# A change to a kernel

A Trainium2 kernel in raw Bass. Each change is traced through the code before it is run; then its result is given, and at the end why.

## The inputs

From the reference program:

~~~python
D_MODEL = 2048
BATCH = 1
SEQ = 256
DEPTH = 1
BRANCH_WIDTH = 1024
N_BRANCHES = 3
BLOCK_Q = 128
NORM_EPS = 1e-6
DA_HEADS = 8
DA_HEAD_DIM = 64
DA_V_DIM = 2 * DA_HEAD_DIM
ML_HEADS = 4
ML_QK_DIM = 128
ML_V_DIM = 256
ML_CONV = 4
ML_CHUNK = 64
ML_QK_WIDTH = 2 * ML_HEADS * ML_QK_DIM
DSA_HEADS = 8
DSA_LATENT = 256
DSA_V_DIM = 128
IDX_HEADS = 16
IDX_DIM = 64
IDX_TOPK_MAX = 256
IN_SPLITS = (
    DA_HEADS * 2 * DA_HEAD_DIM,
    DA_HEADS * 2 * DA_HEAD_DIM,
    DA_HEADS * DA_V_DIM,
    BRANCH_WIDTH,
    ML_QK_WIDTH,
    ML_HEADS * ML_V_DIM,
    2 * ML_HEADS,
    BRANCH_WIDTH,
    BRANCH_WIDTH,
    DSA_HEADS * DSA_LATENT,
    DSA_LATENT,
    IDX_HEADS * IDX_DIM,
    IDX_DIM,
    IDX_HEADS,
    BRANCH_WIDTH,
    N_BRANCHES * D_MODEL,
)
N_IN = sum(IN_SPLITS)
kernel_name = "hybrid_diffattn_mlstm_dsa_gated"
_drawn_inputs = setup_inputs
def setup_inputs(seed: int = 0) -> dict:
    key = jax.random.key(seed)
    ks = jax.random.split(key, 16)
    nrm = jax.random.normal
    f32 = jnp.float32
    x = nrm(ks[0], (BATCH, SEQ, D_MODEL), f32)
    pre_norm_g = 1.0 + 0.02 * nrm(ks[1], (DEPTH, D_MODEL), f32)
    w_in = nrm(ks[2], (DEPTH, D_MODEL, N_IN), f32) * (D_MODEL ** -0.5)
    da_lambda = 0.1 * nrm(ks[3], (DEPTH, 4, DA_HEAD_DIM), f32)
    da_norm_g = 1.0 + 0.02 * nrm(ks[4], (DEPTH, DA_V_DIM), f32)
    ml_conv_w = nrm(ks[5], (DEPTH, ML_CONV, ML_QK_WIDTH), f32) * (ML_CONV ** -0.5)
    ml_conv_b = 0.02 * nrm(ks[6], (DEPTH, ML_QK_WIDTH), f32)
    base = jnp.stack([jnp.zeros((ML_HEADS,), f32), jnp.linspace(3.0, 6.0, ML_HEADS, dtype=f32)])
    ml_gate_b = base[None] + 0.1 * nrm(ks[7], (DEPTH, 2, ML_HEADS), f32)
    ml_norm_g = 1.0 + 0.02 * nrm(ks[8], (DEPTH, ML_V_DIM), f32)
    dsa_kv_norm_g = 1.0 + 0.02 * nrm(ks[9], (DEPTH, DSA_LATENT), f32)
    dsa_ik_norm_g = 1.0 + 0.02 * nrm(ks[10], (DEPTH, IDX_DIM), f32)
    dsa_w_uv = nrm(ks[11], (DEPTH, DSA_HEADS, DSA_LATENT, DSA_V_DIM), f32) * (DSA_LATENT ** -0.5)
    w_branch = nrm(ks[12], (DEPTH, N_BRANCHES, BRANCH_WIDTH, D_MODEL), f32) * (BRANCH_WIDTH ** -0.5)
    w_out = nrm(ks[13], (DEPTH, D_MODEL, D_MODEL), f32) * (D_MODEL ** -0.5)
    post_norm_g = 1.0 + 0.02 * nrm(ks[14], (DEPTH, D_MODEL), f32)
    return {"x": x, "pre_norm_g": pre_norm_g, "w_in": w_in, "da_lambda": da_lambda,
            "da_norm_g": da_norm_g, "ml_conv_w": ml_conv_w, "ml_conv_b": ml_conv_b,
            "ml_gate_b": ml_gate_b, "ml_norm_g": ml_norm_g, "dsa_kv_norm_g": dsa_kv_norm_g,
            "dsa_ik_norm_g": dsa_ik_norm_g, "dsa_w_uv": dsa_w_uv, "w_branch": w_branch,
            "w_out": w_out, "post_norm_g": post_norm_g}
def setup_inputs(seed=0):
    import zlib
    import numpy as np
    out = dict(_drawn_inputs(seed))
    spreads = {}
    factors = {'da_lambda': 8.0,
     'da_norm_g': 4.81,
     'ml_conv_b': 8.0,
     'ml_norm_g': 7.666,
     'dsa_kv_norm_g': 8.0,
     'dsa_ik_norm_g': 3.815,
     'post_norm_g': 3.942}
    for name, (base, spread) in spreads.items():
        noise = np.random.default_rng([zlib.crc32(name.encode()), seed]).standard_normal(out[name].shape)
        drawn = base * np.exp(spread * noise) if base else spread * noise
        out[name] = __import__('jax').numpy.asarray(drawn.astype(out[name].dtype))
    for name, factor in factors.items():
        out[name] = (out[name] * factor).astype(out[name].dtype)
    return out
~~~

## The kernel

This version passes the check below. Parts that the changes do not touch are left out, as marked.

~~~python
import math
from contextlib import ExitStack
import concourse.bass as bass
from concourse import mybir
F32 = mybir.dt.float32
F32R = mybir.dt.float32r
ALU = mybir.AluOpType
ACT = mybir.ActivationFunctionType
AX = mybir.AxisListType
P = 128
D_MODEL = 2048
SEQ = 256
TILES = SEQ // P
KT = D_MODEL // P
WIDTH = 1024
YT = WIDTH // P
BRANCHES = 3
# ... lines 18 to 20 left out
ML_HEADS, ML_QK, ML_V, ML_CONV = 4, 128, 256, 4
DSA_HEADS, DSA_LATENT, DSA_V = 8, 256, 128
IDX_HEADS, IDX_DIM, TOPK = 16, 64, SEQ // 4
# ... lines 24 to 33 left out
KV0, IK0, IW0, IF0, SMALL = 0, 256, 320, 336, 344
X_LOADS = 4
GROUP = 512
UNIT_KT = 2
RING = 4
# ... lines 39 to 44 stand in the diff
    def __init__(self, unit0, group0, turns, units, groups):
        self.unit0, self.group0, self.turns, self.units, self.groups = unit0, group0, turns, units, groups
    def unit(self, i, k):
        return i * self.units + (self.unit0 + k)
    def group(self, i, k):
        return i * self.groups + (self.group0 + k)
    def next(self, turns, units, groups):
        return Part(self.unit0 + self.turns * self.units, self.group0 + self.turns * self.groups,
                    turns, units, groups)
PS = Part(0, 0, 1, FULL_UNITS, 1)
PA = PS.next(4, 2 * FULL_UNITS, 2)
PB = PA.next(4, 2 * FULL_UNITS, 2)
PC = PB.next(4, 2 * FULL_UNITS, 2)
PAIR_UNITS = FULL_UNITS + HALF_UNITS
PP = [PC.next(4, PAIR_UNITS, 2)]
PP.append(PP[0].next(4, PAIR_UNITS, 2))
PP.append(PP[1].next(4, PAIR_UNITS, 2))
PO = PP[2].next(1, 4 * FULL_UNITS, 4)
# ... lines 63 to 73 left out
        self.engine, self.sem, self.base, self.k, self.per, self.i = engine, sem, 0, 0, 0, 0
    def enter(self, i, per):
        self.base, self.i, self.per, self.k = self.base + self.k, i, per, 0
    def leave(self, turns):
        assert self.k == self.per, (self.k, self.per)
        self.base, self.k, self.per, self.i = self.base + turns * self.per, 0, 0, 0
    def step(self, instruction):
        self.k += 1
        instruction.then_inc(self.sem, 1)
        self.engine.wait_ge(self.sem, self.i * self.per + (self.base + self.k))
def build(nc, x, pre_norm_g, w_in, da_lambda, da_norm_g, ml_conv_w, ml_conv_b, ml_gate_b, ml_norm_g,
          dsa_kv_norm_g, dsa_ik_norm_g, dsa_w_uv, w_branch, w_out, post_norm_g, out):
    with ExitStack() as ctx:
        def sb(name, shape, dt=F32):
            return ctx.enter_context(nc.sbuf_tensor(name, shape, dt))
        def sem(name):
            return ctx.enter_context(nc.semaphore(name))
        xhi = sb("xhi", [P, KT, SEQ], F32R)
        xlo = sb("xlo", [P, KT, SEQ], F32R)
# ... lines 93 to 95 left out
        area0 = sb("area0", [P, TILES, 4096])
# ... lines 97 to 101 left out
        small = sb("small", [P, TILES, SMALL])
        ident = sb("ident", [P, P])
        causal = sb("causal", [P, 3 * P])
# ... lines 105 to 109 left out
        da_g = sb("da_g", [P, DA_V])
        ml_g = sb("ml_g", [P, ML_V])
# ... lines 112 to 118 stand in the diff
        da_negmax_c = tiny[:, 16:20]
        da_sum_c = tiny[:, 20:24]
# ... lines 121 to 127 left out
        acol = tiny[:, 80:88].rearrange("p (t h) -> p t h", t=TILES)
        guard = tiny[:, 88:96].rearrange("p (t h) -> p t h", t=TILES)
# ... lines 130 to 135 stand in the diff
        def view(base, at, *shape):
            n = 1
            for s in shape:
                n *= s
            flat = base[:, at:at + n]
            if len(shape) == 2:
                return flat.rearrange("p (a b) -> p a b", a=shape[0])
            if len(shape) == 3:
                return flat.rearrange("p (a b c) -> p a b c", a=shape[0], b=shape[1])
            return flat
        early = mixed[:, :, :].rearrange("p t n -> p (t n)")
        x_sb = mixed
        turned = area0[:, :, :].rearrange("p t n -> p (t n)")[:, 0:KT * SEQ].rearrange("p (k s) -> p k s", k=KT)
# ... lines 149 to 171 left out
        row_a, row_b, row_c, row_negM = (scratch[0:ML_HEADS, 1794 + SEQ * n:1794 + SEQ * (n + 1)] for n in range(4))
        row_one = scratch[0:ML_HEADS, 1280:1280 + SEQ]
        ik2 = view(scratch, 2818, TILES, 2 * IDX_DIM)
        ya_blk = sb("ya_blk", [P, TILES, 256])
        w_uv = area1[:, 0, 0:2048].rearrange("p (h c v) -> p h c v", h=DSA_HEADS, c=2)
# ... lines 177 to 188 stand in the diff
        dsa_s = view(scratch, 1664, 3 * P)
# ... lines 190 to 193 left out
        stream = [[ctx.enter_context(nc.psum_tensor(f"stream{g}{t}", [P, GROUP], F32)) for t in range(TILES)]
# ... lines 195 to 200 stand in the diff
        raw_landed = [sem(f"raw_landed{n}") for n in range(RING)]
# ... lines 202 to 206 left out
        units_done = sem("units_done")
        banks_free = sem("banks_free")
# ... lines 209 to 212 left out
        rstdx_ready, x_turned, h_ready = sem("rstdx_ready"), sem("x_turned"), sem("h_ready")
        xhi_ready, xlo_ready = sem("xhi_ready"), sem("xlo_ready")
        lam_sum_ready, lam_exp_ready = sem("lam_sum_ready"), sem("lam_exp_ready")
# ... lines 216 to 221 stand in the diff
        da_tz, da_pool = sem("da_tz"), sem("da_pool")
# ... lines 223 to 228 left out
        ml_toz, ml_gated = sem("ml_toz"), sem("ml_gated")
# ... lines 230 to 236 stand in the diff
        dsa_logits, dsa_negmax, dsa_exp = sem("dsa_logits"), sem("dsa_negmax"), sem("dsa_exp")
# ... lines 238 to 240 left out
        merged_psum, merged_hi, merged_lo = sem("merged_psum"), sem("merged_hi"), sem("merged_lo")
# ... lines 242 to 252 left out
        def _(sp):
# ... lines 254 to 262 left out
            def load_small(u):
                slot = u % RING
                if u >= RING:
                    sp.wait_ge(wlo_ready, u - RING + 1)
                for at, col, n in ((KV0, COL_DSA_KV, DSA_LATENT), (IK0, COL_IK, IDX_DIM + IDX_HEADS),
                                   (IF0, COL_ML_IF, 2 * ML_HEADS)):
                    sp.dma_start(raw[:, slot, :, at:at + n],
                                 w_in_d[:, UNIT_KT * u:UNIT_KT * (u + 1), col:col + n]
                                 ).then_inc(raw_landed[slot], 16)
            sp.dma_start(rows[0:32, :], ml_conv_w[0].rearrange("j (b d) -> (j b) d", d=P)).then_inc(rows_landed, 16)
            sp.dma_start(rows[32:40, :], ml_conv_b[0].rearrange("(b d) -> b d", d=P)).then_inc(rows_landed, 16)
            sp.dma_start(rows[40:56, :], pre_norm_g[0].rearrange("(b d) -> b d", d=P)).then_inc(rows_landed, 16)
# ... lines 275 to 282 stand in the diff
                sp.dma_start(to, of.partition_broadcast(P)).then_inc(consts_landed, 16)
# ... lines 284 to 319 left out
        def _(pool):
# ... lines 321 to 340 left out
            pool.wait_ge(banks_free, 4 + 2 * PB.group0)
            pool.wait_ge(consts_landed, 6 * 16)
            with pool.Fori(0, PB.turns) as i:
                for s in range(2):
# ... lines 345 to 351 stand in the diff
            pool.wait_ge(banks_free, 4 + 2 * PC.group0)
            pool.wait_ge(rows_copied, 4)
            conv_cols = cols[:, 0:40].rearrange("p (j a h) -> p a h j", a=2, h=ML_HEADS)
            with pool.Fori(0, PC.turns) as i:
# ... lines 356 to 374 left out
                                        ALU.mult).then_inc(ml_E_ready, 1)
# ... lines 376 to 390 stand in the diff
                    h = i * 2 + s
                    pool.wait_ge(units_done, PP[1].unit(i, 6 * s))
# ... lines 393 to 401 left out
        def _(act):
            def round_unit(part, i, k):
                n = k + AHEAD
                slot = (part.unit0 + n) % RING
                width = SMALL if part is PS and n < FULL_UNITS else GROUP
                act.wait_ge(raw_landed[slot], landed_count(part, i, n))
                if part.unit0 + n >= RING:
                    act.wait_ge(units_done, part.unit(i, n) - RING + 1)
                nc.scalar.activation(whi[:, slot, :, 0:width], raw[:, slot, :, 0:width], ACT.Copy
                                     ).then_inc(whi_ready, 1)
            def take_group(part, i, k_end, bank_pair, to, width=GROUP):
                act.wait_ge(units_done, part.unit(i, k_end))
                for t in range(TILES):
                    nc.scalar.activation(to[t], stream[bank_pair][t][:, 0:width], ACT.Copy, scale=rstdx[:, t:t + 1]
                                         ).then_inc(banks_free, 1)
            act.wait_ge(cols_turned, 1)
            nc.scalar.activation(cols[:, :], M[0][:, 0:56], ACT.Copy).then_inc(cols_ready, 1)
            for b in range(8):
# ... lines 420 to 427 stand in the diff
            act.wait_ge(msx_ready, 1)
# ... lines 429 to 431 left out
            act.wait_ge(rstdx_ready, 2)
# ... lines 433 to 438 stand in the diff
                for g in range(2):
# ... lines 440 to 443 left out
            act.wait_ge(prep_turned, 1)
# ... lines 445 to 454 stand in the diff
                for s in range(2):
# ... lines 456 to 468 stand in the diff
                                    nc.scalar.activation(da_s[:, c, a:a + n], da_s[:, c, a:a + n], ACT.Exp,
                                                         bias=da_negmax_c[:, 2 * t + c:2 * t + c + 1],
# ... lines 471 to 518 left out
            def gates(part, i, n0):
                act.wait_ge(units_done, part.unit(i, FULL_UNITS))
                act.wait_ge(prod_ready, i * 2 + (2 * n0 + 2))
                for t in range(TILES):
# ... lines 523 to 541 stand in the diff
# ... lines 542 to 576 left out
            with act.Fori(0, PP[2].turns) as i:
                for v in range(PAIR_UNITS):
                    round_unit(PP[2], i, v)
                    if v == FULL_UNITS - 1:
# ... lines 581 to 594 stand in the diff
                    nc.scalar.activation(out_sb[:, t, g * GROUP:(g + 1) * GROUP], pair[t][:, :], ACT.Copy
# ... lines 596 to 599 left out
        def _(dve):
            steps = Steps(dve, dve_step)
            def split_unit(part, i, k):
                n = k + AHEAD
                slot = (part.unit0 + n) % RING
                width = SMALL if part is PS and n < FULL_UNITS else GROUP
                dve.wait_ge(whi_ready, part.unit(i, n) + 1)
                nc.vector.tensor_tensor(wlo[:, slot, :, 0:width], raw[:, slot, :, 0:width],
                                        whi[:, slot, :, 0:width].bitcast(F32), ALU.subtract).then_inc(wlo_ready, 1)
            nc.vector.memset(spare[0], 0.0).then_inc(banks_free, 4)
            nc.vector.memset(spare[1], 0.0).then_inc(da_o_out, 1)
            nc.vector.memset(spare[2], 0.0).then_inc(ml_h_ready, 2)
            nc.vector.memset(spare[3], 0.0).then_inc(ml_gated, 1)
            nc.vector.memset(spare[4], 0.0).then_inc(ylo_ready, 1)
            nc.vector.memset(spare[5], 0.0).then_inc(idx_added, 1)
            nc.vector.memset(spare[6], 0.0).then_inc(dsa_y, 1)
            nc.vector.memset(spare[7], 0.0).then_inc(gate_tanh, 2)
            nc.vector.memset(spare[8], 0.0).then_inc(prod_ready, 2)
            steps.step(nc.vector.memset(one, 1.0))
            dve.wait_ge(cols_ready, 1)
# ... lines 620 to 629 stand in the diff
            dve.wait_ge(stdx_ready, 1)
# ... lines 631 to 633 left out
# ... lines 634 to 639 stand in the diff
                nc.vector.tensor_reduce(lam2[:, n:n + 1], lam_in[:, 2 * n, :], AX.X, ALU.add).then_inc(lam_sum_ready, 1)
# ... lines 641 to 647 stand in the diff
                                               small[:, :, KV0:KV0 + DSA_LATENT], ALU.mult))
# ... lines 649 to 657 left out
            for t in range(TILES):
                nc.vector.scalar_tensor_tensor(c_sb[:, t, :], small[:, t, KV0:KV0 + DSA_LATENT], rstdkv[:, t:t + 1],
                                               kv_g[:, :], ALU.mult, ALU.mult).then_inc(kv_normed, 1)
                for n in range(2):
                    nc.vector.scalar_tensor_tensor(ik2[:, t, n * IDX_DIM:(n + 1) * IDX_DIM],
                                                   small[:, t, IK0:IK0 + IDX_DIM], rstdkv[:, 2 + t:3 + t],
# ... lines 664 to 683 stand in the diff
            nc.vector.tensor_tensor(row_c, row_c, row_b, ALU.add).then_inc(row_ready, 1)
            dve.wait_ge(masks_ready, 5)
            with dve.Fori(0, PB.turns) as i:
                steps.enter(i, 2 * 8)
                for s in range(2):
# ... lines 689 to 701 stand in the diff
                                                                          DA_DIM ** -0.5, causal[:, :], ALU.mult,
                                                                          ALU.add))
# ... lines 704 to 710 stand in the diff
# ... lines 711 to 812 left out
            def gate_branch(part, i, n0):
                dve.wait_ge(units_done, part.unit(i, PAIR_UNITS))
                dve.wait_ge(gate_tanh, i * 2 + (2 * n0 + 4))
                for t in range(TILES):
                    columns = mixed[:, t, bass.ds(i * GROUP, GROUP)]
                    nc.vector.scalar_tensor_tensor(prod[:, t, :] if n0 else columns, sig[:, t, :], 1.0,
                                                   stream[(part.group0 + 1) % 2][t][:, :], ALU.add, ALU.mult
                                                   ).then_inc(prod_ready, 1)
                if n0:
# ... lines 822 to 835 stand in the diff
                            dve.wait_ge(idx_added, p * 4 + (2 * e + 1))
                            for t, a, n in ((0, 0, P), (1, P, 2 * P)):
                                nc.vector.scalar_tensor_tensor(idx_acc[:, a:a + n], idx_relu[:, e, a:a + n],
# ... lines 839 to 844 stand in the diff
                    dve.wait_ge(yhi_ready, 4 + 4 * n + b + 1)
                    nc.vector.tensor_tensor(ylo[:, 2 * b:2 * b + 2, :], M[b][:, :].rearrange("p (k s) -> p k s", k=2),
# ... lines 847 to 865 stand in the diff
# ... lines 866 to 887 left out
# ... lines 888 to 904 stand in the diff
            dve.wait_ge(out_ss, TILES * ROW_OUT)
            steps.step(nc.vector.tensor_reduce(rstdo, sso, AX.X, ALU.add))
            nc.vector.tensor_scalar(rstdo, rstdo, 1.0 / D_MODEL, EPS, ALU.mult, ALU.add).then_inc(out_ms, 1)
# ... lines 908 to 917 left out
        def _(pe):
            def multiply(part, i, k, u, units, bank_pair, left_hi, left_lo, width=GROUP):
# ... lines 920 to 931 left out
                last.then_inc(units_done, 1)
            def open_banks(part, i, k):
                pe.wait_ge(banks_free, i * (2 * part.groups) + (2 * (part.group0 + k) + 2))
# ... lines 935 to 961 stand in the diff
# ... lines 962 to 972 left out
            with pe.Fori(0, PB.turns) as i:
                for s in range(2):
                    h = i * 2 + s
# ... lines 976 to 990 stand in the diff
# ... lines 991 to 996 left out
                        if u == 5:
                            pe.wait_ge(da_attn, h * 2 + 2)
                            for b in range(3):
                                last = nc.tensor.transpose(M[3][:, b * P:(b + 1) * P], da_a[:, b * P:(b + 1) * P],
# ... lines 1001 to 1006 stand in the diff
# ... lines 1007 to 1054 left out
            def gate_units(part, i, v, n0):
                if v == 0:
                    pe.wait_ge(gate_tanh, i * 2 + (2 * n0 + 2))
                multiply(part, i, v, v, FULL_UNITS, part.group0 % 2, xhi, xlo)
            def branch_units(part, i, v, n0, ylo_count):
                if v == FULL_UNITS:
                    pe.wait_ge(prod_ready, i * 2 + (2 * n0 + 2))
                    pe.wait_ge(banks_free, 4 + 2 * PP[0].group0)
                    pe.wait_ge(ylo_ready, ylo_count)
                multiply(part, i, v, v - FULL_UNITS, HALF_UNITS, (part.group0 + 1) % 2, yhi, ylo)
            def turn_y(area):
                for b in range(4):
                    for j in range(2):
                        for t in range(TILES):
                            kt = 2 * b + j
                            last = nc.tensor.transpose(M[b][:, j * SEQ + t * P:j * SEQ + (t + 1) * P],
                                                       area[:, t, 3 * WIDTH + kt * P:3 * WIDTH + (kt + 1) * P],
# ... lines 1072 to 1097 stand in the diff
                for v in range(PAIR_UNITS):
# ... lines 1099 to 1148 left out
            with pe.Fori(0, PP[2].turns) as i:
                for v in range(PAIR_UNITS):
                    if v < FULL_UNITS:
# ... lines 1152 to 1177 stand in the diff
    import numpy as np
# ... lines 1179 to 1190 left out
~~~

## The check

Each version is built for the chip and then run in the instruction-level simulator with its race detector on. The run must end, and the outputs must be finite and agree with the reference within bounds. A version can fail by a data race, a semaphore race, a deadlock, NaN or inf, wrong values, a read of memory that it has not written, or a refusal by the build. The simulator fills memory that was never written with NaN and refuses most reads of bytes that still belong to an earlier tile.

## Change 1, to the kernel above

~~~diff
--- before.py
+++ after.py
@@ -39,6 +39,7 @@
 AHEAD = 4
 FULL_UNITS = KT // UNIT_KT
 HALF_UNITS = YT // UNIT_KT
+IDX_TURNS = 2
 MASKED = -1e38
 TAKEN = -3e38
 class Part:
@@ -112,7 +113,7 @@
         kv_g = sb("kv_g", [P, DSA_LATENT])
         ik_g = sb("ik_g", [P, IDX_DIM])
         gate_b = sb("gate_b", [P, 2 * ML_HEADS])
-        tiny = sb("tiny", [P, 160])
+        tiny = sb("tiny", [P, 168])
         ssx, rstdx, half_rstdx = tiny[:, 0:2], tiny[:, 2:4], tiny[:, 154:156]
         sskv, rstdkv = tiny[:, 4:8], tiny[:, 8:12]
         neglam, lam2 = tiny[:, 12:13], tiny[:, 14:16]
@@ -130,6 +131,7 @@
         iw_pair = tiny[:, 96:100].rearrange("p (t e) -> p t e", t=TILES)
         top8 = tiny[:, 100:116].rearrange("p (t e) -> p t e", t=TILES)
         gate_in = tiny[:, 116:132].rearrange("p (t e) -> p t e", t=TILES)
+        forget_t = tiny[:, 156:164].rearrange("p (t h) -> p t h", t=TILES)
         conv_h = tiny[:, 132:142].rearrange("p (a j) -> p a j", a=2)
         one = tiny[:, 142:143]
         spare = [tiny[:, 143 + n:144 + n] for n in range(10)]
@@ -177,12 +179,12 @@
         sig = view(area1[:, 1, :], 0, TILES, GROUP)
         prod = view(area1[:, 1, :], 1024, TILES, GROUP)
         room0, room1 = area1[:, 0, 2048:3072], area1[:, 1, 2048:3072]
-        iq_sb = view(room0, 0, TILES, P)
+        iq_sb = ya_blk[:, :, 0:P]
         iqT = view(room0, 256, SEQ)
         idx_acc = view(scratch, 2560, 3 * P)
         select = view(scratch, 1280, 3 * P)
         idx_relu = view(room1, 0, 2, 3 * P)
-        dsa_q = view(room0, 0, TILES, DSA_LATENT)
+        dsa_q = ya_blk[:, :, :]
         dsa_qT = view(room0, 512, 2, SEQ)
         dsa_obT = view(room1, 0, 2, SEQ)
         dsa_pT = view(room1, 512, 3 * P)
@@ -195,6 +197,9 @@
                   for g in range(2)]
         M = [ctx.enter_context(nc.psum_tensor(f"mixer{n}", [P, GROUP], F32)) for n in range(4)]
         banks = [stream[0][0], stream[0][1], stream[1][0], stream[1][1], *M]
+        merge_banks = M + stream[PP[2].group0 % 2] + M[0:2]
+        def out_pair(g):
+            return (PO.group0 + 1 + g) % 2
         x_landed = [sem(f"x_landed{n}") for n in range(X_LOADS)]
         rows_landed = sem("rows_landed")
         consts_landed = sem("consts_landed")
@@ -216,6 +221,7 @@
         kv_ms_ready, kv_std_ready, kv_normed = sem("kv_ms_ready"), sem("kv_std_ready"), sem("kv_normed")
         prep_turned, prep_copied = sem("prep_turned"), sem("prep_copied")
         row_ready, row_act = sem("row_ready"), sem("row_act")
+        da_v_fetched = sem("da_v_fetched")
         da_fetched, da_qkT_psum, da_qkT_ready = sem("da_fetched"), sem("da_qkT_psum"), sem("da_qkT_ready")
         da_scores, da_negmax, da_exp, da_attn = sem("da_scores"), sem("da_negmax"), sem("da_exp"), sem("da_attn")
         da_aT_psum, da_aT_ready, da_av, da_o_out = sem("da_aT_psum"), sem("da_aT_ready"), sem("da_av"), sem("da_o_out")
@@ -230,7 +236,8 @@
         ml_ms, ml_std, yb_ready = sem("ml_ms"), sem("ml_std"), sem("yb_ready")
         ya_fetched, ya_psum = sem("ya_fetched"), sem("ya_psum")
         y_psum, yhi_ready, ylo_ready = sem("y_psum"), sem("yhi_ready"), sem("ylo_ready")
-        gate_tanh, prod_ready, merged, iw_fetched = sem("gate_tanh"), sem("prod_ready"), sem("merged"), sem("iw_fetched")
+        gate_tanh, prod_ready, mixed_added, iw_fetched = (sem("gate_tanh"), sem("prod_ready"), sem("mixed_added"),
+                                                          sem("iw_fetched"))
         idx_fetched, idx_T_psum, iqT_ready = sem("idx_fetched"), sem("idx_T_psum"), sem("iqT_ready")
         idx_scores, idx_relu_ready, idx_added = sem("idx_scores"), sem("idx_relu_ready"), sem("idx_added")
         dsa_fetched, dsa_T_psum, dsa_qT_ready = sem("dsa_fetched"), sem("dsa_T_psum"), sem("dsa_qT_ready")
@@ -275,8 +282,7 @@
             for n in range(X_LOADS):
                 part_of_x = slice(n * D_MODEL // X_LOADS, (n + 1) * D_MODEL // X_LOADS)
                 sp.dma_start(x_sb[:, :, part_of_x], x_d[:, :, part_of_x]).then_inc(x_landed[n], 16)
-            for u in range(RING):
-                load_small(u)
+                load_small(n)
             for to, of in ((lam_in[:, :, :].rearrange("p a b -> p (a b)"), da_lambda[0].rearrange("a b -> (a b)")),
                            (da_g[:, :], da_norm_g[0]), (ml_g[:, :], ml_norm_g[0]), (kv_g[:, :], dsa_kv_norm_g[0]),
                            (ik_g[:, :], dsa_ik_norm_g[0]), (gate_b[:, :], ml_gate_b[0].rearrange("a b -> (a b)"))):
@@ -345,7 +351,8 @@
                     h = i * 2 + s
                     pool.wait_ge(units_done, PB.unit(i, s * FULL_UNITS))
                     for n, to in enumerate((da_q, da_k, da_v)):
-                        nc.gpsimd.tensor_copy(to, area0[:, :, bass.ds(h * P + n * WIDTH, P)]).then_inc(da_fetched, 1)
+                        nc.gpsimd.tensor_copy(to, area0[:, :, bass.ds(h * P + n * WIDTH, P)]
+                                              ).then_inc(da_v_fetched if n == 2 else da_fetched, 1)
                     pool.wait_ge(da_o_out, h + 2)
                     nc.gpsimd.tensor_tensor(da_sq, da_o, da_o, ALU.mult).then_inc(da_pool, 1)
                     nc.gpsimd.tensor_copy(area0[:, :, bass.ds(h * P, P)], da_o).then_inc(da_pool, 1)
@@ -376,15 +383,14 @@
                 pool.wait_ge(ml_h_ready, i * 2 + 4)
                 nc.gpsimd.tensor_tensor(ml_sq, ml_h, ml_h, ALU.mult).then_inc(ml_pool, 1)
                 nc.gpsimd.tensor_copy(area1[:, :, bass.ds(i * ML_V + WIDTH, ML_V)], ml_h).then_inc(ml_pool, 1)
-            pool.wait_ge(yb_ready, ML_HEADS * TILES)
             pool.wait_ge(banks_free, 4 + 2 * PP[0].group0)
-            with pool.Fori(0, PP[0].turns) as i:
-                for s in range(2):
-                    pool.wait_ge(units_done, PP[0].unit(i, 6 * s))
-                    nc.gpsimd.tensor_copy(iq_sb, area0[:, :, bass.ds(i * 256 + (2048 + P * s), P)]
+            with pool.Fori(0, IDX_TURNS) as i:
+                for s in range(4):
+                    pool.wait_ge(units_done, PP[0].unit(i, 3 * s))
+                    nc.gpsimd.tensor_copy(iq_sb, area0[:, :, bass.ds(i * 512 + (2048 + P * s), P)]
                                           ).then_inc(idx_fetched, 1)
-                    pool.wait_ge(idx_added, i * 8 + (4 * s + 1))
-                    nc.gpsimd.tensor_copy(iw_pair, small[:, :, bass.ds(i * 4 + (IW0 + 2 * s), 2)]
+                    pool.wait_ge(idx_added, i * 16 + (4 * s + 1))
+                    nc.gpsimd.tensor_copy(iw_pair, small[:, :, bass.ds(i * 8 + (IW0 + 2 * s), 2)]
                                           ).then_inc(iw_fetched, 1)
             with pool.Fori(0, PP[1].turns) as i:
                 for s in range(2):
@@ -420,8 +426,8 @@
                 act.wait_ge(h_ready, 2 * b + 2)
                 nc.scalar.activation(xhi[:, 2 * b:2 * b + 2, :], turned[:, 2 * b:2 * b + 2, :], ACT.Copy
                                      ).then_inc(xhi_ready, 1)
-                if b >= 4:
-                    round_unit(PS, 0, b - 4 - AHEAD)
+                if b in (1, 3, 5, 7):
+                    round_unit(PS, 0, b // 2 - AHEAD)
             for t in range(TILES):
                 nc.scalar.activation(area1[:, t, 0:D_MODEL], x_sb[:, t, :], ACT.Square,
                                      accum_out=ssx[:, t:t + 1]).then_inc(ssx_ready, 1)
@@ -433,6 +439,10 @@
             take_group(PS, 0, FULL_UNITS, 0, [small[:, t, :] for t in range(TILES)], SMALL)
             act.wait_ge(lam_sum_ready, 2)
             nc.scalar.activation(lam2, lam2, ACT.Exp).then_inc(lam_exp_ready, 1)
+            act.wait_ge(row_ready, 1)
+            nc.scalar.activation(forget_t, forget_t, ACT.Exp).then_inc(row_act, 1)
+            act.wait_ge(row_act, 1)
+            nc.scalar.activation(forget_t, forget_t, ACT.Ln, bias=one).then_inc(row_act, 1)
             act.wait_ge(kv_ms_ready, 1)
             nc.scalar.activation(rstdkv[:, 0:4], rstdkv[:, 0:4], ACT.Sqrt).then_inc(kv_std_ready, 1)
             with act.Fori(0, PA.turns) as i:
@@ -445,10 +455,6 @@
             nc.scalar.activation(cT, M[0][:, :].rearrange("p (c s) -> p c s", c=2), ACT.Copy).then_inc(prep_copied, 1)
             act.wait_ge(prep_turned, 2)
             nc.scalar.activation(ikT, M[1][:, 0:SEQ], ACT.Copy).then_inc(prep_copied, 1)
-            act.wait_ge(row_ready, 1)
-            nc.scalar.activation(row_c, row_c, ACT.Exp).then_inc(row_act, 1)
-            act.wait_ge(row_act, 1)
-            nc.scalar.activation(row_c, row_c, ACT.Ln, bias=one[0:ML_HEADS, :]).then_inc(row_act, 1)
             act.wait_ge(row_ready, 2)
             nc.scalar.activation(row_c, row_c, ACT.Exp, scale=-1.0).then_inc(row_act, 1)
             with act.Fori(0, PB.turns) as i:
@@ -456,13 +462,13 @@
                     h = i * 2 + s
                     for u in range(FULL_UNITS):
                         round_unit(PB, i, s * FULL_UNITS + u)
-                        if u == 0:
+                        if u == 1:
                             act.wait_ge(da_qkT_psum, h + 1)
                             nc.scalar.activation(da_qkT, M[0][:, :].rearrange("p (a s) -> p a s", a=2), ACT.Copy
                                                  ).then_inc(da_qkT_ready, 1)
                             nc.scalar.activation(da_sig, area0[:, :, bass.ds(h * P + 3 * WIDTH, P)], ACT.Tanh,
                                                  scale=0.5).then_inc(da_tz, 1)
-                        if u == 2:
+                        if u == 3:
                             act.wait_ge(da_negmax, h * 2 + 2)
                             for t, a, n in ((0, 0, P), (1, P, 2 * P)):
                                 for c in range(2):
@@ -523,19 +529,24 @@
                     nc.scalar.activation(sig[:, t, :], stream[part.group0 % 2][t][:, :], ACT.Tanh,
                                          scale=half_rstdx[:, t:t + 1]).then_inc(gate_tanh, 1)
             act.wait_ge(yb_ready, ML_HEADS * TILES)
-            with act.Fori(0, PP[0].turns) as i:
+            with act.Fori(0, IDX_TURNS) as i:
                 for v in range(PAIR_UNITS):
                     round_unit(PP[0], i, v)
-                    s, u = v // 6, v % 6
-                    p = i * 2 + s
-                    if u == 1:
+                    s, u = v // 3, v % 3
+                    p = i * 4 + s
+                    if u == 0:
                         act.wait_ge(idx_T_psum, p + 1)
                         nc.scalar.activation(iqT, M[0][:, 0:SEQ], ACT.Copy).then_inc(iqT_ready, 1)
-                    if u == 4:
+                    if u == 2:
                         act.wait_ge(idx_scores, p + 1)
                         for e in range(2):
                             nc.scalar.activation(idx_relu[:, e, :], M[1 + e][:, 0:3 * P], ACT.Relu
                                                  ).then_inc(idx_relu_ready, 1)
+                    if v == FULL_UNITS - 1:
+                        gates(PP[0], i, 0)
+            with act.Fori(IDX_TURNS, PP[0].turns) as i:
+                for v in range(PAIR_UNITS):
+                    round_unit(PP[0], i, v)
                     if v == FULL_UNITS - 1:
                         gates(PP[0], i, 0)
             def turn_y(n):
@@ -581,14 +592,14 @@
                         gates(PP[2], i, 8)
             for b in range(8):
                 act.wait_ge(merged_psum, b + 1)
-                nc.scalar.activation(xhi[:, 2 * b:2 * b + 2, :], banks[4 + b % 4][:, :].rearrange("p (k s) -> p k s", k=2),
+                nc.scalar.activation(xhi[:, 2 * b:2 * b + 2, :], merge_banks[b][:, :].rearrange("p (k s) -> p k s", k=2),
                                      ACT.Copy).then_inc(merged_hi, 1)
             for g in range(ROW_OUT):
                 for u in range(FULL_UNITS):
                     if PO.unit0 + g * FULL_UNITS + u + AHEAD < ALL_UNITS:
                         round_unit(PO, 0, g * FULL_UNITS + u)
                 act.wait_ge(units_done, PO.unit0 + (g + 1) * FULL_UNITS)
-                pair = stream[(PO.group0 + g) % 2]
+                pair = stream[out_pair(g)]
                 for t in range(TILES):
                     nc.scalar.activation(mixed[:, t, 0:GROUP], pair[t][:, :], ACT.Square,
                                          accum_out=sso[:, t, g:g + 1]).then_inc(out_ss, 1)
@@ -620,10 +631,10 @@
             for b in range(8):
                 dve.wait_ge(x_turned, b + 1)
                 for k in range(2 * b, 2 * b + 2):
-                    nc.vector.tensor_scalar(turned[:, k, :], banks[(b + 1) % 8][:, (k % 2) * SEQ:(k % 2 + 1) * SEQ],
+                    nc.vector.tensor_scalar(turned[:, k, :], banks[b][:, (k % 2) * SEQ:(k % 2 + 1) * SEQ],
                                             cols[:, 40 + k:41 + k], None, ALU.mult).then_inc(h_ready, 1)
-                if b >= 5:
-                    split_unit(PS, 0, b - 5 - AHEAD)
+                if b in (2, 4, 6):
+                    split_unit(PS, 0, b // 2 - 1 - AHEAD)
             split_unit(PS, 0, 3 - AHEAD)
             dve.wait_ge(ssx_ready, 2)
             nc.vector.tensor_scalar(rstdx, ssx, 1.0 / D_MODEL, EPS, ALU.mult, ALU.add).then_inc(msx_ready, 1)
@@ -634,6 +645,13 @@
             for u in range(FULL_UNITS):
                 split_unit(PS, 0, u)
             dve.wait_ge(consts_landed, 6 * 16)
+            dve.wait_ge(banks_free, 4 + 2 * PA.group0)
+            for t in range(TILES):
+                last = nc.vector.tensor_tensor(gate_in[:, t, :], small[:, t, IF0:IF0 + 2 * ML_HEADS], gate_b[:, :],
+                                               ALU.add)
+            steps.step(last)
+            steps.step(nc.vector.tensor_scalar(forget_t, gate_in[:, :, ML_HEADS:], -1.0, None, ALU.mult))
+            nc.vector.tensor_tensor(forget_t, gate_in[:, :, ML_HEADS:], forget_t, ALU.min).then_inc(row_ready, 1)
             steps.step(nc.vector.tensor_tensor(lam_in[:, 0:4:2, :], lam_in[:, 0:4:2, :], lam_in[:, 1:4:2, :],
                                                ALU.mult))
             for n in range(2):
@@ -641,7 +659,6 @@
             dve.wait_ge(lam_exp_ready, 1)
             steps.step(nc.vector.tensor_tensor(neglam, lam2[:, 1:2], lam2[:, 0:1], ALU.subtract))
             steps.step(nc.vector.tensor_scalar(neglam, neglam, LAM_INIT, None, ALU.subtract))
-            dve.wait_ge(banks_free, 4 + 2 * PA.group0)
             junk = view(scratch, 0, TILES, DSA_LATENT)
             junk2 = view(scratch, 512, TILES, IDX_DIM)
             steps.step(nc.vector.tensor_tensor(junk, small[:, :, KV0:KV0 + DSA_LATENT],
@@ -664,20 +681,15 @@
                                                    ik_g[:, :], ALU.mult, ALU.mult).then_inc(kv_normed, 1)
             steps.step(nc.vector.tensor_scalar(small[:, :, IW0:IW0 + IDX_HEADS], small[:, :, IW0:IW0 + IDX_HEADS],
                                                IDX_HEADS ** -0.5 * IDX_DIM ** -0.5, None, ALU.mult))
-            for t in range(TILES):
-                nc.vector.tensor_tensor(gate_in[:, t, :], small[:, t, IF0:IF0 + 2 * ML_HEADS], gate_b[:, :],
-                                        ALU.add).then_inc(kv_normed, 1)
+            dve.wait_ge(row_act, 2)
+            nc.vector.scalar_tensor_tensor(gate_in[:, :, ML_HEADS:], gate_in[:, :, ML_HEADS:], 0.0, forget_t,
+                                           ALU.min, ALU.subtract).then_inc(kv_normed, 1)
             with dve.Fori(0, PA.turns) as i:
                 for k in range(2 * FULL_UNITS):
                     split_unit(PA, i, k)
             dve.wait_ge(prep_turned, 3)
             steps.step(nc.vector.memset(row_one, 1.0))
-            steps.step(nc.vector.tensor_scalar(row_c, M[2][0:ML_HEADS, SEQ:2 * SEQ], -1.0, None, ALU.mult))
-            nc.vector.tensor_tensor(row_c, M[2][0:ML_HEADS, SEQ:2 * SEQ], row_c, ALU.min).then_inc(row_ready, 1)
-            dve.wait_ge(row_act, 2)
-            steps.step(nc.vector.scalar_tensor_tensor(row_b, M[2][0:ML_HEADS, SEQ:2 * SEQ], 0.0, row_c,
-                                                      ALU.min, ALU.subtract))
-            steps.step(nc.vector.tensor_tensor_scan(row_c, row_one, row_b, 0.0, ALU.mult, ALU.add))
+            steps.step(nc.vector.tensor_tensor_scan(row_c, row_one, M[2][0:ML_HEADS, SEQ:2 * SEQ], 0.0, ALU.mult, ALU.add))
             steps.step(nc.vector.tensor_tensor(row_a, M[2][0:ML_HEADS, 0:SEQ], row_c, ALU.subtract))
             steps.step(nc.vector.tensor_tensor_scan(row_b, row_a, row_a, 0.0, ALU.max, ALU.max))
             steps.step(nc.vector.tensor_scalar(row_negM, row_b, -1.0, None, ALU.mult))
@@ -689,13 +701,13 @@
                     h = i * 2 + s
                     for u in range(FULL_UNITS):
                         split_unit(PB, i, s * FULL_UNITS + u)
-                        if u == 0:
+                        if u == 1:
                             dve.wait_ge(da_tz, h + 1)
                             z = area0[:, :, bass.ds(h * P + 3 * WIDTH, P)]
                             steps.step(nc.vector.scalar_tensor_tensor(da_sig, da_sig, 1.0, z, ALU.add, ALU.mult))
                             nc.vector.tensor_tensor(z, da_sig, da_g[:, :].unsqueeze(1).broadcast_to([P, TILES, P]),
                                                     ALU.mult)
-                        if u == 1:
+                        if u == 2:
                             dve.wait_ge(da_scores, h + 1)
                             for c in range(2):
                                 steps.step(nc.vector.scalar_tensor_tensor(da_s[:, c, :], M[1 + c][:, 0:3 * P],
@@ -704,7 +716,7 @@
                             for t, a, n in ((0, 0, P), (1, P, 2 * P)):
                                 nc.vector.tensor_reduce(da_negmax_c[:, 2 * t:2 * t + 2], da_s[:, :, a:a + n], AX.X,
                                                         ALU.max, negate=True).then_inc(da_negmax, 1)
-                        if u == 3:
+                        if u == 4:
                             dve.wait_ge(da_exp, h * 4 + 4)
                             steps.step(nc.vector.reciprocal(da_rsum_c, da_sum_c))
                             steps.step(nc.vector.tensor_scalar(da_rsum_c[:, 1:4:2], da_rsum_c[:, 1:4:2], neglam, None,
@@ -822,14 +834,14 @@
                     for t in range(TILES):
                         dve.wait_ge(prod_ready, i * 2 + (2 * n0 + t + 3))
                         columns = mixed[:, t, bass.ds(i * GROUP, GROUP)]
-                        steps.step(nc.vector.tensor_tensor(columns, columns, prod[:, t, :], ALU.add))
+                        nc.vector.tensor_tensor(columns, columns, prod[:, t, :], ALU.add).then_inc(mixed_added, 1)
             nc.vector.tensor_copy(idx_acc, causal[:, :])
-            with dve.Fori(0, PP[0].turns) as i:
+            with dve.Fori(0, IDX_TURNS) as i:
                 for v in range(PAIR_UNITS):
                     split_unit(PP[0], i, v)
-                    s, u = v // 6, v % 6
-                    p = i * 2 + s
-                    if u == 5:
+                    s, u = v // 3, v % 3
+                    p = i * 4 + s
+                    if u == 2:
                         dve.wait_ge(idx_relu_ready, p * 2 + 2)
                         dve.wait_ge(iw_fetched, p + 1)
                         for e in range(2):
@@ -839,6 +851,22 @@
                                                                iw_pair[:, t, e:e + 1], idx_acc[:, a:a + n],
                                                                ALU.mult, ALU.add).then_inc(idx_added, 1)
                 gate_branch(PP[0], i, 0)
+            dve.wait_ge(idx_added, 1 + 4 * IDX_HEADS // 2)
+            rounds = TOPK // 8 // (PP[0].turns - IDX_TURNS)
+            with dve.Fori(IDX_TURNS, PP[0].turns) as i:
+                steps.enter(i - IDX_TURNS, 2 * rounds)
+                for v in range(PAIR_UNITS):
+                    split_unit(PP[0], i, v)
+                    if v % 2 == 1 and v // 2 < rounds:
+                        for t, a, n in ((0, 0, P), (1, P, 2 * P)):
+                            last = nc.vector.max(top8[:, t, :], idx_acc[:, a:a + n])
+                        steps.step(last)
+                        for t, a, n in ((0, 0, P), (1, P, 2 * P)):
+                            last = nc.vector.match_replace(idx_acc[:, a:a + n], top8[:, t, :], idx_acc[:, a:a + n],
+                                                           TAKEN)
+                        steps.step(last)
+                gate_branch(PP[0], i, 0)
+                steps.leave(PP[0].turns - IDX_TURNS)
             dve.wait_ge(prod_ready, 2 + 2 * PP[0].turns)
             def turn_y(n):
                 for b in range(4):
@@ -847,19 +875,10 @@
                                             yhi[:, 2 * b:2 * b + 2, :].bitcast(F32), ALU.subtract
                                             ).then_inc(ylo_ready, 1)
             turn_y(0)
-            dve.wait_ge(idx_added, 1 + 4 * IDX_HEADS // 2)
-            steps.step(nc.vector.tensor_copy(select, idx_acc))
-            for r in range(TOPK // 8):
-                for t, a, n in ((0, 0, P), (1, P, 2 * P)):
-                    last = nc.vector.max(top8[:, t, :], select[:, a:a + n])
-                steps.step(last)
-                for t, a, n in ((0, 0, P), (1, P, 2 * P)):
-                    last = nc.vector.match_replace(select[:, a:a + n], top8[:, t, :], select[:, a:a + n], TAKEN)
-                steps.step(last)
-            steps.step(nc.vector.tensor_scalar(select, select, 0.5 * (MASKED + TAKEN), MASKED, ALU.is_gt, ALU.mult))
+            steps.step(nc.vector.tensor_scalar(select, idx_acc, 0.5 * (MASKED + TAKEN), MASKED, ALU.is_gt, ALU.mult))
             steps.step(nc.vector.tensor_tensor(select, select, causal[:, :], ALU.min))
             with dve.Fori(0, PP[1].turns) as i:
-                steps.enter(i, 2 * 4 + 2)
+                steps.enter(i, 2 * 4)
                 for v in range(PAIR_UNITS):
                     split_unit(PP[1], i, v)
                     s, u = v // 6, v % 6
@@ -888,17 +907,15 @@
                 gate_branch(PP[1], i, 4)
                 steps.leave(PP[1].turns)
             turn_y(1)
+            dve.wait_ge(mixed_added, 2 * PP[1].turns)
             with dve.Fori(0, PP[2].turns) as i:
-                steps.enter(i, 2)
                 for v in range(PAIR_UNITS):
                     split_unit(PP[2], i, v)
                 gate_branch(PP[2], i, 8)
-                steps.leave(PP[2].turns)
-            nc.vector.memset(spare[9], 0.0).then_inc(merged, 1)
             for b in range(8):
                 dve.wait_ge(merged_hi, b + 1)
                 nc.vector.tensor_tensor(xlo[:, 2 * b:2 * b + 2, :],
-                                        banks[4 + b % 4][:, :].rearrange("p (k s) -> p k s", k=2),
+                                        merge_banks[b][:, :].rearrange("p (k s) -> p k s", k=2),
                                         xhi[:, 2 * b:2 * b + 2, :].bitcast(F32), ALU.subtract).then_inc(merged_lo, 1)
             for k in range(PO.units - AHEAD):
                 split_unit(PO, 0, k)
@@ -935,27 +952,31 @@
             pe.wait_ge(masks_ready, 1)
             pe.wait_ge(rows_landed, 3 * 16)
             nc.tensor.transpose(M[0][:, 0:56], rows[:, :], ident[0:56, 0:56]).then_inc(cols_turned, 1)
-            for b in range(8):
+            def turn_x(b):
                 if b % 2 == 0:
                     pe.wait_ge(x_landed[b // 2], 16)
-                if b == 3:
+                if b == 4:
                     pe.wait_ge(cols_ready, 1)
                 for j in range(2):
                     for t in range(TILES):
                         kt = 2 * b + j
-                        last = nc.tensor.transpose(banks[(b + 1) % 8][:, j * SEQ + t * P:j * SEQ + (t + 1) * P],
+                        last = nc.tensor.transpose(banks[b][:, j * SEQ + t * P:j * SEQ + (t + 1) * P],
                                                    x_sb[:, t, kt * P:(kt + 1) * P], ident[:, :])
                 last.then_inc(x_turned, 1)
-            pe.wait_ge(h_ready, KT)
+            for b in range(4):
+                turn_x(b)
+            pe.wait_ge(h_ready, 4)
             for u in range(FULL_UNITS):
                 pe.wait_ge(xlo_ready, u + 1)
                 multiply(PS, 0, u, u, FULL_UNITS, 0, xhi, xlo, SMALL)
+                if u < 4:
+                    turn_x(4 + u)
             with pe.Fori(0, PA.turns) as i:
                 for g in range(2):
                     open_banks(PA, i, g)
                     for u in range(FULL_UNITS):
                         multiply(PA, i, g * FULL_UNITS + u, u, FULL_UNITS, (PA.group0 + g) % 2, xhi, xlo)
-            pe.wait_ge(kv_normed, 6 + TILES)
+            pe.wait_ge(kv_normed, 7)
             for c in range(2):
                 for t in range(TILES):
                     last = nc.tensor.transpose(M[0][:, c * SEQ + t * P:c * SEQ + (t + 1) * P],
@@ -976,15 +997,15 @@
                     open_banks(PB, i, s)
                     for u in range(FULL_UNITS):
                         multiply(PB, i, s * FULL_UNITS + u, u, FULL_UNITS, (PB.group0 + s) % 2, xhi, xlo)
-                        if u == 0:
-                            pe.wait_ge(da_fetched, h * 3 + 3)
+                        if u == 1:
+                            pe.wait_ge(da_fetched, h * 2 + 2)
                             pe.wait_ge(da_o_out, h + 1)
                             for n, of in enumerate((da_q, da_k)):
                                 for t in range(TILES):
                                     last = nc.tensor.transpose(M[0][:, n * SEQ + t * P:n * SEQ + (t + 1) * P],
                                                                of[:, t, :], ident[:, :])
                             last.then_inc(da_qkT_psum, 1)
-                        if u == 1:
+                        if u == 2:
                             pe.wait_ge(da_qkT_ready, h + 1)
                             pe.wait_ge(row_act, 3)
                             for c in range(2):
@@ -1001,6 +1022,7 @@
                                                            ident[:, :])
                             last.then_inc(da_aT_psum, 1)
                         if u == 6:
+                            pe.wait_ge(da_v_fetched, h + 1)
                             pe.wait_ge(da_aT_ready, h + 1)
                             nc.tensor.matmul(M[0][:, 0:P], da_aT[:, 0:P], da_v[:, 0, :], start=True, stop=True)
                             for t in range(TILES):
@@ -1072,26 +1094,32 @@
                                                        ident[:, :])
                     last.then_inc(y_psum, 1)
             pe.wait_ge(banks_free, 4 + 2 * (PP[0].group0 - 1))
-            with pe.Fori(0, PP[0].turns) as i:
+            with pe.Fori(0, IDX_TURNS) as i:
                 for v in range(PAIR_UNITS):
-                    s, u = v // 6, v % 6
-                    p = i * 2 + s
+                    s, u = v // 3, v % 3
+                    p = i * 4 + s
                     if v < FULL_UNITS:
                         gate_units(PP[0], i, v, 0)
                     else:
                         branch_units(PP[0], i, v, 0, 5)
-                    if u == 1:
+                    if u == 0:
                         pe.wait_ge(idx_fetched, p + 1)
                         for t in range(TILES):
                             last = nc.tensor.transpose(M[0][:, t * P:(t + 1) * P], iq_sb[:, t, :], ident[:, :])
                         last.then_inc(idx_T_psum, 1)
-                    if u == 3:
+                    if u == 1:
                         pe.wait_ge(iqT_ready, p + 1)
                         for e in range(2):
                             d = slice(e * IDX_DIM, (e + 1) * IDX_DIM)
                             nc.tensor.matmul(M[1 + e][:, 0:P], iqT[d, 0:P], ikT[d, 0:P], start=True, stop=True)
                             last = nc.tensor.matmul(M[1 + e][:, P:3 * P], iqT[d, P:], ikT[d, :], start=True, stop=True)
                         last.then_inc(idx_scores, 1)
+            with pe.Fori(IDX_TURNS, PP[0].turns) as i:
+                for v in range(PAIR_UNITS):
+                    if v < FULL_UNITS:
+                        gate_units(PP[0], i, v, 0)
+                    else:
+                        branch_units(PP[0], i, v, 0, 5)
             pe.wait_ge(idx_relu_ready, IDX_HEADS)
             turn_y(area1)
             with pe.Fori(0, PP[1].turns) as i:
@@ -1152,26 +1180,32 @@
                         gate_units(PP[2], i, v, 8)
                     else:
                         branch_units(PP[2], i, v, 8, 13)
-            pe.wait_ge(merged, 1)
-            for b in range(8):
-                if b >= 4:
-                    pe.wait_ge(merged_lo, b - 3)
+            def turn_merged(b):
                 for j in range(2):
                     for t in range(TILES):
                         kt = 2 * b + j
-                        last = nc.tensor.transpose(banks[4 + b % 4][:, j * SEQ + t * P:j * SEQ + (t + 1) * P],
+                        last = nc.tensor.transpose(merge_banks[b][:, j * SEQ + t * P:j * SEQ + (t + 1) * P],
                                                    mixed[:, t, kt * P:(kt + 1) * P], ident[:, :])
                 last.then_inc(merged_psum, 1)
-            pe.wait_ge(merged_lo, 8)
+            pe.wait_ge(gate_tanh, 2 + 2 * 4 * BRANCHES)
+            pe.wait_ge(mixed_added, 2 * (4 * (BRANCHES - 1) - 1))
+            for b in range(6):
+                turn_merged(b)
             for g in range(ROW_OUT):
                 if g == 0:
-                    pe.wait_ge(gate_tanh, 2 + 2 * 4 * BRANCHES)
+                    pe.wait_ge(prod_ready, 2 + 2 * 4 * BRANCHES)
                 elif g == 1:
-                    pe.wait_ge(prod_ready, 2 + 2 * 4 * BRANCHES)
+                    pe.wait_ge(merged_lo, 6)
                 else:
                     pe.wait_ge(out_copied, TILES * (g - 1))
                 for u in range(FULL_UNITS):
-                    multiply(PO, 0, g * FULL_UNITS + u, u, FULL_UNITS, (PO.group0 + g) % 2, xhi, xlo)
+                    if g == 0:
+                        pe.wait_ge(merged_lo, u + 1)
+                    multiply(PO, 0, g * FULL_UNITS + u, u, FULL_UNITS, out_pair(g), xhi, xlo)
+                    if g == 0 and u == 1:
+                        pe.wait_ge(mixed_added, 2 * 4 * (BRANCHES - 1))
+                        turn_merged(6)
+                        turn_merged(7)
 _INS = ["x", "pre_norm_g", "w_in", "da_lambda", "da_norm_g", "ml_conv_w", "ml_conv_b", "ml_gate_b", "ml_norm_g",
         "dsa_kv_norm_g", "dsa_ik_norm_g", "dsa_w_uv", "w_branch", "w_out", "post_norm_g"]
 def kernel(**inputs):
~~~

### Trace

1. Hunks in order.
 - Constant `IDX_TURNS = 2`.
 - `tiny` grows from 160 to 168 columns. `forget_t` takes `tiny[:, 156:164]`.
 - `iq_sb` and `dsa_q` move from `room0` to `ya_blk`.
 - New `merge_banks` and `out_pair(g)`. New semaphores `da_v_fetched` and `mixed_added`; `merged` goes.
 - SP: `load_small(n)` is interleaved with the x loads.
 - Pool: V fetch counts on its own semaphore; the index loop runs 2 turns of 4 pairs; the `yb_ready` wait goes.
 - ACT: `round_unit(PS, ...)` at b = 1, 3, 5, 7; Exp and Ln now act on `forget_t`, before the kv Sqrt; the PB steps move one unit later; the index loop is split; the merge uses `merge_banks`; the output uses `out_pair`.
 - DVE: `turned` reads `banks[b]`; `split_unit(PS, ...)` at b = 2, 4, 6; forget gate by columns; PB steps move by one; top-k moves into the last two PP[0] turns; `mixed_added` replaces the steps.
 - PE: x transposes become `turn_x(b)`, four before the PS units and four between them; `kv_normed` threshold 7; PB moves by one; index loop split; merge transposes interleaved with output group 0.

2. Layout of `tiny`. `half_rstdx` is 154:156, the spares are columns 143 to 152, `gate_in` is 116:132, `conv_h` is 132:142 and `one` is 142. `forget_t` ends at 164, below 168, so it overlaps none of these printed views. The growth is 32 bytes per partition.

3. SP. `X_LOADS` and `RING` are both 4, so `load_small(n)` for n = 0..3 loads the same four units as the removed loop. For u < 4 it waits on nothing, so SP gets through these lines.

4. x banks. `banks` is stream00, stream01, stream10, stream11, M0..M3. `turn_x(0..3)` writes the stream banks and `turn_x(4)` writes M0. M0 held the transposed `rows`, which ACT copies to `cols` with `cols_ready`; `if b == 4: pe.wait_ge(cols_ready, 1)` covers that. Are the PS accumulation banks free? PS uses pair 0, which is `banks[0]` and `banks[1]`; `pe.wait_ge(h_ready, 4)` means k = 0..3 were read, exactly those two banks. That reuse is ordered.

5. Production of the PS weight units on ACT. Loop: `act.wait_ge(h_ready, 2 * b + 2)`, then `round_unit(PS, 0, b // 2 - AHEAD)`, where n = k + AHEAD = b // 2.
 - b = 1: h_ready 4, makes whi unit 0.
 - b = 3: h_ready 8, makes whi unit 1.
 - b = 5: h_ready 12, makes whi unit 2.
 - b = 7: h_ready 16, makes whi unit 3.

6. Production on DVE. Each b waits `x_turned >= b + 1`, writes two k tiles (h_ready +2), and at b = 2, 4, 6 splits n = b // 2 - 1.
 - b = 2: x_turned 3, wlo unit 0.
 - b = 4: x_turned 5, wlo unit 1.
 - b = 6: x_turned 7, wlo unit 2.
 - after the loop (x_turned 8): `split_unit(PS, 0, 3 - AHEAD)`, wlo unit 3.

7. Consumption on PE. The order in its stream is turn_x(0..3), wait h_ready 4, then for each u: wait `xlo_ready >= u + 1`, `multiply(PS, 0, u, ...)`, then `turn_x(4 + u)` if u < 4. The body of `multiply` is left out. It is handed `left_hi` and `left_lo` and ends in `last.then_inc(units_done, 1)`; the ring's `whi` and `wlo` of unit u are what it multiplies by.

8. First trips.
 - u = 0: x_turned is 4. DVE passes b = 0..3, h_ready reaches 8, ACT makes whi 0 and 1, DVE makes wlo 0 after b = 2. Unit 0 can run. turn_x(4) gives x_turned 5.
 - u = 1: DVE b = 4 passes on x_turned 5, h_ready 10, and wlo 1 follows since whi 1 exists. Unit 1 runs. turn_x(5) gives x_turned 6.
 - u = 2: DVE b = 5 passes, h_ready 12, ACT b = 5 makes whi 2. wlo 2 needs DVE to pass b = 6, which waits for x_turned 7. The seventh increment comes from turn_x(6).

9. Where does turn_x(6) stand? With u = 2 the call is after `multiply(PS, 0, 2, ...)`. PE stands in that multiply for wlo unit 2; DVE stands at `dve.wait_ge(x_turned, 7)` before it can issue that split. Nothing else on the printed path raises x_turned: its increments come from `turn_x` alone, one per call. PE waits on DVE and DVE on PE.

10. Does the cycle depend on the hidden wait in `multiply`? Could it use only whi and defer wlo? Unit 3 answers this. whi unit 3 is issued by ACT at b = 7 after h_ready 16, hence after DVE b = 7, hence after x_turned 8, hence after turn_x(7), which PE issues after multiply of u = 3. So even a multiply that waited only on whi would hang one unit later. Only a multiply with no wait on either operand would escape, and that would read weights not yet written. The old order did all eight transposes before any multiply, so these waits were met there.

11. Could some slack let PE proceed? A later instruction cannot pass the wait: instructions in an engine's stream follow it in order, and the Trainium skill allows PE only to pull LDWEIGHTS ahead of in-flight matmuls, with MATMULs starting in program order. A transpose is a MATMUL, so turn_x(6) cannot move ahead. `xlo_ready >= 3` adds nothing: xhi of b = 2 is ready early.

12. Remaining places, briefly. Top-k: rounds = 8 // 2 = 4 per turn, at v = 1, 3, 5, 7, two steps each, so 8 = `2 * rounds`; the `assert` in `leave` holds. Index loop: p runs 0..7, `idx_added` gains 4 per pair, and 1 + 32 is awaited before top-k. `kv_normed`: 2 + 4 + 1 = 7, as PE waits. `da_fetched` 2 per head plus `da_v_fetched` 1 per head match the waits.

13. Merge: pair 0..3 in M, 4 and 5 in the PP[2] gate pair, 6 and 7 in M0 and M1. Group 0 waits `merged_lo >= u + 1`; after u = 1 merged_lo is at least 2, so M0 and M1 have been read by DVE before turn_merged(6) and (7). Units 6 and 7 then follow. That interleave places its transposes before the multiplies that need them, unlike the x one.

14. Weighing. The x interleave is met near the start and on every schedule: PE in PS unit 2, DVE at x_turned 7, ACT soon at h_ready 14. No earlier fault was found in the printed lines; the omitted wait inside `multiply` is the only unseen link. The forecast is a deadlock.

Verdict before the run: it deadlocks (chance of passing: 4 in 100).

### Result

The version deadlocked.

~~~text
DeadlockException: Deadlock detected!
simulate(): machine quiescent with 60 timeline(s) still parked — deadlock:
  core 0 I-1152: parked on SemWait { wait: SyncWait { sync_type: semaphore, id: 129, ant_name: Some("xhi_ready"), wait_mode: sem_ge_imm, wait_value: Some(7), wait_reg: None }, receive_overhead_ns: 35 }
  core 0 I-1472: parked on SemWait { wait: SyncWait { sync_type: semaphore, id: 128, ant_name: Some("h_ready"), wait_mode: sem_ge_imm, wait_value: Some(14), wait_reg: None }, receive_overhead_ns: 8 }
  core 0 I-2612: parked on SemWait { wait: SyncWait { sync_type: semaphore, id: 127, ant_name: Some("x_turned"), wait_mode: sem_ge_imm, wait_value: Some(7), wait_reg: None }, receive_overhead_ns: 7 }
[cut]
~~~

## Trying a fix

Step 9 found this cycle: x_turned 7 is DVE's b = 6 wait, h_ready 14 is ACT's; xhi_ready 7 likely a left-out xlo producer. PE's entry is cut. A repair must issue turn_x(6) before unit 2 and turn_x(7) before unit 3; pairing turns after units 0 and 1 does.

~~~diff
--- before.py
+++ after.py
@@ -540,4 +540,5 @@
                     if u == 2:
                         act.wait_ge(idx_scores, p + 1)
+                        act.wait_ge(idx_added, p * 4 + 1)
                         for e in range(2):
                             nc.scalar.activation(idx_relu[:, e, :], M[1 + e][:, 0:3 * P], ACT.Relu
@@ -836,5 +837,5 @@
                         columns = mixed[:, t, bass.ds(i * GROUP, GROUP)]
                         nc.vector.tensor_tensor(columns, columns, prod[:, t, :], ALU.add).then_inc(mixed_added, 1)
-            nc.vector.tensor_copy(idx_acc, causal[:, :])
+            steps.step(nc.vector.tensor_copy(idx_acc, causal[:, :]))
             with dve.Fori(0, IDX_TURNS) as i:
                 for v in range(PAIR_UNITS):
@@ -970,6 +971,7 @@
                 pe.wait_ge(xlo_ready, u + 1)
                 multiply(PS, 0, u, u, FULL_UNITS, 0, xhi, xlo, SMALL)
-                if u < 4:
-                    turn_x(4 + u)
+                if u < 2:
+                    turn_x(4 + 2 * u)
+                    turn_x(5 + 2 * u)
             with pe.Fori(0, PA.turns) as i:
                 for g in range(2):
~~~

Unit 1 needs x_turned 5 and finds 6; units 2 and 3 find 8. Two hidden races are closed too: with three units per pair, Relu could overwrite idx_relu before DVE's previous adds, and the first adds came too early to order the idx_acc copy. The new idx_added wait counts only earlier pairs, so it closes no cycle. Left-out uses of M and ya_blk, after Pool lost its yb_ready wait, remain the main risk. Chance of passing: 77 in 100.

The patched version passed the check.

The run confirms that the cycle is gone; the patched version was not run on a chip. The patch cures the fault and keeps the interleave, but `turn_x(6)` and `turn_x(7)` no longer stand behind units 2 and 3. The "must" in the try is too strict: it holds only while ACT and DVE make the weight units where change 1 puts them. Making these units earlier on ACT and DVE would also serve. The two hidden races were never reported: no run tested the `idx_added` wait or the stepped copy alone, so neither is proven needed.

## Why change 1 failed

The rule comes from the code: before it makes a product, a producer must not wait for something that its consumer issues only after waiting for that product. Before the change all eight transposes preceded any multiply, so no `x_turned` wait ahead of a weight unit depended on a transpose that PE issued after waiting for that unit. The same semaphore cycle would hang a chip (not run).

The trace in hindsight. The forecast was right. Steps 8 and 9 decided it, and they hold. Steps 7, 9 and 10 rested on the left-out body of `multiply`. The parked waits fit that PE stalls in unit 2, but PE's entry is cut, so that it awaits `wlo` of unit 2 is inferred. Step 12 counted the increments of the index loop, but did not ask whether Relu waits for the adds of the pair before, or what orders the copy into `idx_acc` before the first adds. Step 10's unit 3 was not reached in the failing run; by the code it needs eight transposes and has seven. The patched version, which issues all eight before unit 2, passed.

To carry over. When transposes are interleaved with the multiplies of one PE stream, count for each multiply how many transposes precede it, and compare that with the number that the engines preparing its weight unit wait for first.
